# A change to a kernel

A Trainium2 kernel in raw Bass. Each change is traced through the code before it is run; then its result is given, and at the end why.

## The inputs

From the reference program:

~~~python
D_MODEL = 1024
BATCH = 1
SEQ = 512
DEPTH = 1
HEAD_DIM = 64
FOX_HEADS = 8
NSA_HEADS = 8
NSA_KV_GROUPS = 2
NSA_REP = NSA_HEADS // NSA_KV_GROUPS
CMP_BLOCK = 32
CMP_STRIDE = 16
CMP_HIDDEN = 256
SLC_BLOCK = 64
SLC_TOPK = 16
WINDOW = 512
Q_BLOCK = 128
REL_BUCKETS = 32
REL_MAX_DIST = 128
D_FF = 4 * D_MODEL
RMS_EPS = 1e-6
NEG_INF = -1e30
FORCED_SCORE = 1e4
SCALE = HEAD_DIM ** -0.5
FOX_W = FOX_HEADS * HEAD_DIM
NSA_W = NSA_HEADS * HEAD_DIM
KV_W = NSA_KV_GROUPS * HEAD_DIM
IN_SPLITS = (FOX_W, FOX_W, FOX_W, FOX_HEADS,
             NSA_W, KV_W, KV_W, KV_W, KV_W, KV_W, KV_W, 3 * NSA_HEADS,
             D_MODEL, D_MODEL)
IN_WIDTH = sum(IN_SPLITS)
N_META = 16
BLOCK = 128
PAD = BLOCK - N_META
WINDOW_2 = 128
A_HEADS = 8
A_KV_HEADS = 2
A_HEAD_DIM = 64
B_HEADS = 8
B_HEAD_DIM = 64
B_Q_RANK = 256
B_KV_RANK = 128
IDX_HEADS = 4
IDX_DIM = 64
TOPK_MAX = 256
N_BUCKETS = 32
MAX_DISTANCE = 128
TOTAL_HEADS = A_HEADS + B_HEADS
EPS = 1e-6
NEG = -1e30
def setup_inputs(seed=0):
    out = dict(first_inputs(seed))
    for name, value in second_inputs(seed + 1).items():
        if name != "x":
            out[name + "_2"] = value
    return out
def setup_inputs(seed=0):
    import zlib
    import numpy as np
    out = dict(_drawn_inputs(seed))
    spreads = {}
    factors = {'cmp_pe_k': 4.62,
     'b_gates_2': 8.0,
     'q_norm_g_2': 8.0,
     'kv_norm_g_2': 4.542,
     'idx_k_ln_g_2': 4.916,
     'idx_k_ln_b_2': 8.0,
     'sinks_2': 29.869,
     'rel_bias_2': 2.739,
     'ffn_norm_g_2': 3.489}
    for name, (base, spread) in spreads.items():
        noise = np.random.default_rng([zlib.crc32(name.encode()), seed]).standard_normal(out[name].shape)
        drawn = base * np.exp(spread * noise) if base else spread * noise
        out[name] = jnp.asarray(drawn.astype(out[name].dtype))
    for name, factor in factors.items():
        out[name] = (out[name] * factor).astype(out[name].dtype)
    return out
~~~

## The kernel

This version passes the check below. Parts that the changes do not touch are left out, as marked.

~~~python
from contextlib import ExitStack
import numpy as np
import concourse.bass as bass
from concourse import mybir
F = mybir.dt.float32
R = mybir.dt.float32r
BF = mybir.dt.bfloat16
ALU = mybir.AluOpType
ACT = mybir.ActivationFunctionType
AX = mybir.AxisListType
T = 512
NM = 16
TM = T + NM
D = 1024
H = 8
# ... lines 16 to 21 left out
NREP = -3e38
EPS = 1e-6
NOH = 1024
NR_ = 672
# ... lines 26 to 59 left out
def C(fn, *args, **kw):
    return lambda: fn(*args, **kw)
def build(nc, d, out):
    tiles = tile_list()
    with ExitStack() as ctx:
        def sb(name, shape, dt=F):
            return ctx.enter_context(nc.sbuf_tensor(name, shape, dt))
        def sem(name):
            return ctx.enter_context(nc.semaphore(name))
        nds = [0]
        class Queue:
            def __init__(self, name, eng):
                self.eng, self.sem, self.n, self.q, self.seen = eng, sem(name), 0, [], {}
            def wait(self, *toks):
                for tok in toks:
                    if tok is None:
                        continue
                    if isinstance(tok, list):
                        self.wait(*tok)
                        continue
                    s, v = tok
                    if self.seen.get(id(s), 0) < v:
                        self.seen[id(s)] = v
                        self.q.append(lambda s=s, v=v: self.eng.wait_ge(s, v))
            def op(self, fn, *toks, inc=True):
                self.wait(*toks)
                if not inc:
                    self.q.append(fn)
                    return None
                self.n += 1
                self.q.append(lambda: fn().then_inc(self.sem, 1))
                return (self.sem, self.n)
            def dma(self, dst, src, ds, *toks):
                self.wait(*toks)
                if ds is None:
                    nds[0] += 1
                    ds = [sem(f"s_dma{nds[0]}"), 0]
                self.q.append(lambda: self.eng.dma_start(dst, src).then_inc(ds[0], 16))
                ds[1] += 16
                return (ds[0], ds[1])
        PE = Queue("s_pe", nc.tensor)
        DV = Queue("s_dv", nc.vector)
        AC = Queue("s_ac", nc.scalar)
        PL = Queue("s_pl", nc.gpsimd)
        SP = Queue("s_sp", nc.sync)
        pe, dv, ac, pl = nc.tensor, nc.vector, nc.scalar, nc.gpsimd
        def dsem(name):
            return [sem(name), 0]
        Ah, Al = sb("Ah", [128, 8, TM], R), sb("Al", [128, 8, TM], R)
        Bh, Bl = sb("Bh", [128, 8, T], R), sb("Bl", [128, 8, T], R)
        WH = [sb(f"WH{i}", [128, 1024], R) for i in range(SPL)]
        WL = [sb(f"WL{i}", [128, 1024], R) for i in range(SPL)]
        WR = [sb(f"WR{i}", [128, 1024]) for i in range(RAW)]
        XT = sb("XT", [128, 8 * TM])
        AR = sb("AR", [128, 20288])
        CTX = sb("CTX", [128, 2 * T])
# ... lines 116 to 127 stand in the diff
        vals = CST[:, 187:191]
        qn = CST[:, 192:194]
        kvn = CST[:, 194:195]
# ... lines 131 to 139 stand in the diff
        loaded, ready = {}, {}
        st = {"dma": 0, "split": 0, "use": 0, "ns": 0}
        def load_tile():
            j = st["dma"]
            if j >= len(tiles):
                return
            st["dma"] += 1
            s, n = j % RAW, tiles[j][2]
            loaded[j] = SP.dma(WR[s][:, 0:n], d["w"][j, :, 0:n], raw_sem[s], raw_free[s])
        for _ in range(RAW):
            load_tile()
        def split_tile():
# ... lines 152 to 155 left out
            name, _, n, split = tiles[j]
# ... lines 157 to 160 left out
            p = st["ns"] % SPL
            st["ns"] += 1
            hi = AC.op(C(ac.copy, WH[p][:, 0:n], WR[s][:, 0:n]), loaded[j], split_free[p])
            lo = DV.op(C(dv.tensor_tensor, WL[p][:, 0:n], WR[s][:, 0:n], WH[p][:, 0:n].bitcast(F), ALU.subtract),
                       hi, loaded[j], split_free[p])
# ... lines 166 to 171 stand in the diff
            st["use"] += 1
            while st["split"] <= j + (SPL - 1 if tiles[j][3] else 0) and st["split"] < len(tiles):
# ... lines 174 to 179 stand in the diff
            if tiles[j][3]:
                split_free[ready[j][1]] = tok
            else:
                raw_free[j % RAW] = tok
                load_tile()
        def mm(o, l, r, start, stop, *toks, inc=False):
            return PE.op(C(pe.matmul, o, l, r, start=start, stop=stop), *toks, inc=inc)
        def feat(name, src, nk, o, *toks, kmap=None, ncol=T, cols=None, om=None, skip0=0):
            j, p = next_tile(name)
            PE.wait(*toks)
            w = cols or (lambda W, k: W[:, k * 128:(k + 1) * 128])
            sh, sl = src
            for k in range(nk):
                PE.wait(kmap[k] if kmap else None)
                a, b = w(WH[p], k), w(WL[p], k)
                s0, e = k == 0, k == nk - 1
                mm(o, a, sh(k, 0, T), s0, False)
                mm(o, a, sl(k, 0, T), False, False)
                last = mm(o, b, sh(k, 0, T), False, e, inc=e)
            if om is not None:
                for k in range(nk):
                    a, b = w(WH[p], k), w(WL[p], k)
                    s0, e = k == 0, k == nk - 1
                    mm(om, a, sh(k, T, TM), s0, False)
                    mm(om, a, sl(k, T, TM), False, False)
                    last = mm(om, b, sh(k, T, TM), False, e, inc=e)
            tile_done(j, last)
# ... lines 207 to 272 stand in the diff
        NQ = AR[:, 8192:10240].rearrange("p (a t) -> p a t", a=4)
        KS = AR[:, 10240:11264].rearrange("p (g t) -> p g t", g=2)
        KW = AR[:, 11264:12288].rearrange("p (g t) -> p g t", g=2)
        V2 = AR[:, 12288:13312].rearrange("p (a t) -> p a t", a=4)
        FG = AR[:, 13312:13440].rearrange("p (a t) -> p a t", a=4)
        BC = AR[:, 13440:14432].rearrange("p (a h n) -> p a h n", a=4, h=H)
        MK = AR[:, 14432:14944]
        EB = [AR[:, 14944 + 528 * i:15472 + 528 * i] for i in range(2)]
        PB = [AR[:, 16000 + 528 * i:16528 + 528 * i] for i in range(2)]
        PTB = [AR[:, 17056 + 640 * i:17696 + 640 * i] for i in range(2)]
        OB = [AR[:, 18336 + 512 * i:18848 + 512 * i] for i in range(2)]
        OT = AR[:, 19360:19872]
        SM = AR[:, 19872:20288]
# ... lines 286 to 316 left out
        def toep(dst, c0, base, width, *toks):
            tk = []
            for a in range(8):
                src = bass.AP(tensor=d["scr"].tensor, offset=c0 * 16 * NR_ + base - 16 * a,
                              ap=[[NR_ - 1, 16], [16 * NR_, H], [1, width]])
                tk.append(PL.dma(dst[16 * a:16 * a + 16, :, :], src, None, *toks))
            return tk
        bf_tok = toep(BFX, 0, 143, T, g_tok, done)
        arena_tok = [done, last, gt, g_tok]
        AC.wait(done)
        DV.wait(done)
        nb = [0]
        def pb():
            nb[0] += 1
            return nb[0] % 2
# ... lines 332 to 340 left out
        def tokmajor(name, widths, n, ks, mt=False, banks=(0, 1, 2, 3), mbank=None):
            k = 0
            for q, cnt in enumerate(ks):
                j, p = next_tile(name)
                for a in range(4):
                    PE.wait(free[banks[a]])
                    for kk in range(cnt):
                        kx = k + kk
                        PE.wait(hk[kx])
# ... lines 350 to 355 left out
                if mt:
                    PE.wait(free[mbank])
                    for kk in range(cnt):
                        kx = k + kk
                        PE.wait(hk[kx])
# ... lines 361 to 378 left out
        LF = OB[0][0:8, :]
        LT = OB[1][0:8, :]
# ... lines 381 to 383 left out
        t1 = DV.op(C(dv.tensor_scalar, LF, bank(4)[0:8, :], bfor, None, ALU.add), last, arena_tok)
        free[4] = t1
        t2 = DV.op(C(dv.scalar_tensor_tensor, out=LT, in0=LF, scalar=-1.0, in1=LF, op0=ALU.mult, op1=ALU.max), t1)
        t3 = AC.op(C(ac.activation, LT, LT, ACT.Exp, scale=-1.0), t2)
        t3 = AC.op(C(ac.activation, LT, LT, ACT.Ln, bias=1.0), t3)
        t4 = DV.op(C(dv.scalar_tensor_tensor, out=LF, in0=LF, scalar=0.0, in1=LT, op0=ALU.min,
                                                   op1=ALU.subtract), t3)
        t4 = DV.op(C(dv.memset, LT, 1.0), t4)
        ct_tok = DV.op(C(dv.tensor_tensor_scan, CTX[0:8, 0:T], LT, LF, 0.0, ALU.mult, ALU.add), t4)
        cn_tok = DV.op(C(dv.tensor_scalar, CTX[0:8, T:2 * T], CTX[0:8, 0:T], -1.0, None, ALU.mult), ct_tok)
        t1 = AC.op(C(ac.activation, GT, FG[:, :, 8:32].rearrange("p a (h b) -> p a h b", h=H), ACT.Tanh,
                                         scale=0.5), fg_tok)
# ... lines 396 to 401 left out
        for i in range(2):
            b = pb()
            t = feat("kv", hA, 8, bank(b), free[b])
            X = XKV[i]
# ... lines 406 to 413 left out
        for i, X in ((0, KS), (1, KW)):
# ... lines 415 to 429 left out
        UU = OT
        for i, name in ((0, "w1k"), (1, "w1v")):
            PE.wait([free[b] for b in (2, 3, 4, 5)], ks_tok[1], kv_all, c2_tok)
# ... lines 433 to 498 left out
        def group(qT, kTf, bias, blocks, Vf, extra, toks, vtoks, done):
# ... lines 500 to 505 left out
            for h in range(H):
                u = {}
                def scores(h=h, u=u):
# ... lines 509 to 512 left out
                    PE.wait([free[2], free[3]] if wide else free[b], toks)
# ... lines 514 to 531 left out
                def turn(h=h, u=u):
# ... lines 533 to 536 left out
                    PE.wait([free[4], free[5]] if big else free[b], u["x"])
# ... lines 538 to 550 left out
                    c0, c1 = 128 * first, 128 * nslot
# ... lines 552 to 556 left out
                def values(h=h, u=u):
                    PE.wait(u["tk"], vtoks, free[ob] if h == 0 else None)
                    o = bank(ob)[:, 64 * h:64 * h + 64]
                    for m, (c, w) in enumerate(blocks):
                        pv = mm(o, u["pt"][0:w, 128 * m:128 * m + 128], Vf(h, m), m == 0, m == nslot - 1,
                                inc=m == nslot - 1)
# ... lines 563 to 568 left out
        def finish(pv, x, ob, gs, o, mult, toks, first=True, tmp=None):
            t = DV.op(C(dv.reciprocal, rcp[gs], rsm[gs]), x)
            if mult is not None:
                t = DV.op(C(dv.tensor_tensor, rcp[gs], rcp[gs], mult, ALU.mult), t, toks)
            dst = o if first else tmp
            t = DV.op(C(dv.tensor_tensor,
                dst.rearrange("p (h d) -> p h d", h=H), bank(ob).rearrange("p (h d) -> p h d", h=H),
                rcp[gs][:, :].rearrange("p (h u) -> p h u", u=1).to_broadcast([128, H, HD]), ALU.mult), t, pv, toks)
            free[ob] = t
            gfree[gs] = t
            if not first:
                t = DV.op(C(dv.tensor_tensor, o, o, tmp, ALU.add), t)
            return t
        def to_B(o, qt, k0, tok, b):
# ... lines 583 to 585 left out
            hi = Bh[:, k0:k0 + 4, 128 * qt:128 * qt + 128]
            lo = Bl[:, k0:k0 + 4, 128 * qt:128 * qt + 128]
            src = bank(b).rearrange("p (a c) -> p a c", a=4)
# ... lines 589 to 592 left out
        b_tok = []
# ... lines 594 to 597 left out
        for qt in range(4):
# ... lines 599 to 603 left out
            def done(pv, x, ob, gs, qt=qt):
# ... lines 605 to 616 left out
        ON = [FQ[:, 2, :], FQ[:, 3, :], FK[:, 0, :], FK[:, 1, :]]
        alld_tok = [(PE.sem, PE.n), (DV.sem, DV.n)]
        onf = [None] * 4
        for qt in range(4):
# ... lines 621 to 626 left out
            PE.wait(free[2], free[3], kc_tok, nq_tok)
            for h in range(H):
                last = mm(bank(2 + h % 2)[:, 31 * (h // 2):31 * (h // 2) + 31], nqh(h)[:, q0:q0 + 128],
                          kcT[64 * (h % 2):64 * (h % 2) + 64, 31 * (h // 4):31 * (h // 4) + 31], True, True,
                          inc=h == H - 1)
# ... lines 632 to 645 left out
            PE.wait(free[4], free[5], x)
# ... lines 647 to 654 left out
            PE.wait(tk, vc_tok, free[ob])
# ... lines 656 to 662 left out
        for qt in range(4):
            q0 = 128 * qt
            for br, KX, v0 in ((1, KS, 0), (2, KW, 128)):
                def done(pv, x, ob, gs, qt=qt, br=br):
                    onf[qt] = t = finish(pv, x, ob, gs, ON[qt], GT[:, qt, :, br], [onf[qt], gate_tok], first=False,
                                         tmp=OT2[br - 1])
                    def turn_out():
                        _, bt = to_B(ON[qt], qt, 4, t, qt % 2)
                        b_tok.append(bt)
                    if br == 2:
                        later.append([3, turn_out])
                group(lambda h, q0=q0: nqh(h)[:, q0:q0 + 128],
                      lambda h, a, b, KX=KX: KX[64 * (h % 2):64 * (h % 2) + 64, h // 4, a:b],
                      lambda h, q0=q0: BFX[:, h, 384 - q0:512], [(128 * m, 128) for m in range(qt + 1)],
# ... lines 677 to 683 stand in the diff
            gf, tf = [None] * 4, [None] * 4
            mt = []
            ga, gb, br, wo, bg = names
            for i in range(8):
                tt = []
                for w, nm in ((0, ga), (1, gb)):
# ... lines 690 to 692 left out
                    if bg is None:
                        t1 = AC.op(C(ac.activation, G[sl], bank(b), ACT.Tanh, scale=0.5), t, gf[sl])
# ... lines 695 to 698 left out
                    t2 = PL.op(C(pl.tensor_scalar, G[sl], G[sl], 0.5, 0.5, ALU.mult, ALU.add), t1)
# ... lines 700 to 702 left out
                PE.wait(free[bb[0]], free[bb[1]], bt)
# ... lines 704 to 718 left out
                t = DV.op(C(dv.tensor_tensor, M[:, i, :], T1[s0], T1[s0 + 1], ALU.add),
                          tf[s0], tf[s0 + 1])
                tf[s0] = tf[s0 + 1] = t
                mt.append(t)
            pe_done = last
            km = {}
            for k in range(8):
                km[k] = split_to(Ah[:, k, 0:T], Al[:, k, 0:T], M[:, k, :], mt[k], pe_done)
            xt = []
# ... lines 728 to 745 stand in the diff
                b = pb()
                t = feat("f1", hA, 8, bank(b), free[b], kmap=hk if q == 0 else None)
                sl = 2 * (i % 4)
                free[b] = t1 = AC.op(C(ac.activation, RT[sl], bank(b), ACT.Relu), t, rf[sl])
                t2 = DV.op(C(dv.tensor_tensor, RT[sl + 1], RT[sl], RT[sl], ALU.mult), t1, rf[sl + 1])
                rf[sl] = t2
                km[i] = split_to(Bh[:, i, :], Bl[:, i, :], RT[sl + 1], t2, pe_b)
                rf[sl + 1] = km[i]
# ... lines 754 to 775 stand in the diff
        def v3(o, a, n):
            return AR[:, o:o + a * n].rearrange("p (a t) -> p a t", a=a)
        AQ = v3(0, 4, 512)
        QB = v3(2048, 4, 512)
        KB = v3(4096, 4, TM)
        VB = v3(6208, 4, 512)
        VBm = AR[0:NM, 8256:8768]
        BA = v3(8768, 8, 256)
        AK = v3(10816, 2, TM)
        AV = v3(11872, 4, 128)
        AVm = AR[0:NM, 12384:12512]
        IQ = v3(12512, 2, 512)
        IK = AR[:, 13536:14064]
        SCo = [14064, 14208, 14480, 14880]
        SCw = [144, 272, 400, 528]
        SMK = AR[:, 14064 + 1344:14064 + 1344 + 672].bitcast(BF)
        so = [0, 144, 416, 816]
        base = 14064 + 1344 + 672
        EB = [AR[:, base + 528 * i:base + 528 * i + 528] for i in range(2)]
        PB = [AR[:, base + 1056 + 528 * i:base + 1056 + 528 * i + 528] for i in range(2)]
        PTB = [AR[:, base + 2112 + 640 * i:base + 2112 + 640 * i + 640] for i in range(2)]
        OB = [AR[:, base + 3392:base + 3904], CTX[:, 0:512]]
        OT = CTX[:, 512:1024]
        SM = AR[:, base + 3904:20288]
        nmx = [SM[:, 8 * i:8 * i + 8] for i in range(4)]
        rsm = [SM[:, 32 + 8 * i:40 + 8 * i] for i in range(4)]
        rcp = [SM[:, 64 + 8 * i:72 + 8 * i] for i in range(4)]
# ... lines 803 to 859 stand in the diff
        n_ = [0]
        for qt in (3, 2, 1, 0):
            w = SCw[qt]
            S = AR[:, SCo[qt]:SCo[qt] + w]
            tk = None
            for h in range(4):
# ... lines 866 to 868 left out
                PE.wait(free[b], free[b + 1], iq_tok, ik_tok)
                hb = 64 * (h % 2)
                for c0, c1 in ([(0, w)] if w <= T else [(0, T), (T, w)]):
# ... lines 872 to 876 left out
                if h == 0:
                    tk = DV.op(C(dv.scalar_tensor_tensor, out=S[:, w - 144:w], in0=rl[s][:, w - 144:w],
                                 scalar=IW[:, qt, 0:1], in1=CS2[:, 128:272], op0=ALU.mult, op1=ALU.add),
                               t1, iw_tok, c2_tok)
                    if w > 144:
                        tk = DV.op(C(dv.tensor_scalar, S[:, 0:w - 144], rl[s][:, 0:w - 144], IW[:, qt, 0:1], None,
                                     ALU.mult), t1)
                else:
                    tk = DV.op(C(dv.scalar_tensor_tensor,
                        out=S, in0=rl[s][:, 0:w], scalar=IW[:, qt, h:h + 1], in1=S,
# ... lines 887 to 892 stand in the diff
        t1 = DV.op(C(dv.tensor_copy, ckr[:, 0:T], bank(b)), t)
        free[b] = t1
        t1 = DV.op(C(dv.tensor_copy, ckr[:, T:TM], bank(4)[:, 0:NM]), t)
        free[4] = t1
        bqr = VB[:, 0:2, :]
        for i in range(2):
# ... lines 899 to 921 stand in the diff
        t2 = DV.op(C(dv.tensor_copy, AK[64:128, 1, NM:TM], bank(b)[64:128, :]), t)
        free[b] = t2
# ... lines 924 to 934 stand in the diff
            PE.wait(free[b], bq2[0], bq2[1])
            for k in range(2):
                a, c = WH[p][:, 512 * k + 128 * i:512 * k + 128 * i + 128], WL[p][:, 512 * k + 128 * i:512 * k + 128 * i + 128]
                mm(bank(b), a, Bh[:, k, :], k == 0, False)
                mm(bank(b), a, Bl[:, k, :], False, False)
                last = mm(bank(b), c, Bh[:, k, :], False, k == 1, inc=k == 1)
            free[b] = qb_tok = evac(QB[:, i, :], bank(b), 0.125, last, eng=AC)
# ... lines 942 to 945 left out
        PE.wait(ck2[0])
        for i in range(4):
            b = pb()
            a, c = WH[p][:, 128 * i:128 * i + 128], WL[p][:, 128 * i:128 * i + 128]
            for o, x0, x1, bb in ((bank(b), 0, T, b), (bank(4)[:, 0:NM], T, TM, 4)):
                PE.wait(free[bb])
# ... lines 952 to 956 left out
        for a in range(5):
            b = pb()
            np_ = 128 if a < 4 else NM
            c0 = 128 * a if a < 4 else T
            wa, wb = WH[p][:, 512:1024], WL[p][:, 512:1024]
            PE.wait(free[b])
            mm(bank(b)[0:np_, :], ckh[:, c0:c0 + np_], wa, True, False)
            mm(bank(b)[0:np_, :], ckl[:, c0:c0 + np_], wa, False, False)
            last = mm(bank(b)[0:np_, :], ckh[:, c0:c0 + np_], wb, False, True, inc=True)
            free[b] = vb_tok = evac(VB[:, a, :] if a < 4 else VBm, bank(b)[0:np_, :], 1.0, last)
        tile_done(j, last)
        ckb_tok = last
        al_tok = [(e.sem, e.n) for e in (PE, DV, AC)]
        efree = [al_tok, al_tok]
        pfree = [al_tok, al_tok]
        ptfree = [al_tok, al_tok]
        gfree = [None] * 4
        obf = [al_tok, al_tok]
        aqh, qbh = NH_(AQ), NH_(QB)
# ... lines 976 to 992 stand in the diff
                                                               ALU.is_gt, ALU.mult), rounds[qt])
        for qt in range(4):
            q0 = 128 * qt
            kst = 0 if qt == 0 else q0 - 112
            if qt == 0:
                blocks = [(0, NM), (NM, 128)]
# ... lines 999 to 1005 left out
            def done(pv, x, ob, gs, qt=qt):
# ... lines 1007 to 1026 left out
        for qt in range(4):
# ... lines 1028 to 1030 left out
            def ext2(h, c0, c1, qt=qt):
                return [(IDB[:, :], SMK[:, so[qt] + c0:so[qt] + c1])]
            def done(pv, x, ob, gs, qt=qt):
                O = OB[qt % 2]
                t = finish(pv, x, ob, gs, O, None, obf[qt % 2])
                def turn_out():
                    obf[qt % 2], bt = to_B(O, qt, 4, t, qt % 2)
                    b_tok.append(bt)
                later.append([3, turn_out])
            group(lambda h, q0=q0: qbh(h)[:, q0:q0 + 128], lambda h, a, b: kbh(h)[:, a:b],
                  lambda h, q0=q0: BBX[:, h, 384 - q0:TM], blocks,
# ... lines 1042 to 1054 stand in the diff
                b = 2 * (i % 2)
                tg = feat("fg", hA, 8, bank(b), free[b], kmap=hk if ci == 0 else None)
                tu = feat("fu", hA, 8, bank(b + 1), free[b + 1])
                sl = 2 * (i % 4)
                t1 = AC.op(C(ac.activation, RT[sl], bank(b), ACT.Tanh, scale=0.5), tg, rf[sl])
                t2 = DV.op(C(dv.scalar_tensor_tensor,
                    out=RT[sl], in0=RT[sl], scalar=1.0, in1=bank(b), op0=ALU.add, op1=ALU.mult), t1, tg)
                free[b] = t2
                t3 = DV.op(C(dv.scalar_tensor_tensor,
                    out=RT[sl + 1], in0=RT[sl], scalar=0.5, in1=bank(b + 1), op0=ALU.mult, op1=ALU.mult),
                    t2, tu, rf[sl + 1])
                free[b + 1] = rf[sl] = t3
                km[i] = split_to(Bh[:, i, :], Bl[:, i, :], RT[sl + 1], t3, pe_b)
                rf[sl + 1] = km[i]
# ... lines 1069 to 1082 stand in the diff
            for q, reg in ((SP, block.sync), (PE, block.tensor), (DV, block.vector), (AC, block.scalar),
                           (PL, block.gpsimd)):
                def run(e, q=q):
                    for fn in q.q:
                        fn()
                reg(run)
def columns(w, c0, n=128):
    k = w.shape[0] // 128
    return w[:, c0:c0 + n].reshape(k, 128, n).transpose(1, 0, 2).reshape(128, k * n)
def rows(w, k0, nk):
# ... lines 1093 to 1104 left out
def layout(a):
# ... lines 1106 to 1115 left out
    for j, (name, i, n, _) in enumerate(tiles):
        if name in col:
            w, c0 = col[name]
# ... lines 1119 to 1168 left out
    cs2 = np.zeros((128, 296), np.float32)
# ... lines 1170 to 1183 left out
def kernel(**inputs):
# ... lines 1185 to 1189 left out
    d["scr"] = nc.dram_tensor("scr_tmp", (24, 16, NR_), F, kind="Internal").ap()
    d["x2"] = nc.dram_tensor("x2_tmp", (128, 8, T), F, kind="Internal").ap()
# ... lines 1192 to 1196 left out
~~~

## The check

Each version is built for the chip and then run in the instruction-level simulator with its race detector on. The run must end, and the outputs must be finite and agree with the reference within bounds. A version can fail by a data race, a semaphore race, a deadlock, NaN or inf, wrong values, a read of memory that it has not written, or a refusal by the build. The simulator fills memory that was never written with NaN and refuses most reads of bytes that still belong to an earlier tile.

## Change 1, to the kernel above

~~~diff
--- before.py
+++ after.py
@@ -116,12 +116,13 @@
         CS2 = sb("CS2", [128, 416])
         CST = sb("CST", [128, 196])
         ONE = sb("ONE", [128, 1])
+        NS = sb("NS", [128, 24])
         IDB = sb("IDB", [128, 128], BF)
         PSA = ctx.enter_context(nc.psum_tensor("PSA", [128, 8, 512], F))
         PSF = PSA[:, :, :].rearrange("p b c -> p (b c)")
         def bank(i):
             return PSA[:, i, :]
-        ident, ones = CST[:, 0:128], ONE[:, 0:1].to_broadcast([128, 128])
+        ident = CST[:, 0:128]
         gv = [CST[:, 128 + 8 * i:136 + 8 * i] for i in range(6)]
         one_h = CST[0:8, 178:186]
         bfor = CST[0:8, 186:187]
@@ -131,9 +132,10 @@
         c_tok = SP.dma(CST[:, :], d["cst"], None)
         c2_tok = PL.dma(CS2[:, 0:416], d["cs1"], None)
         one_tok = DV.op(C(dv.memset, ONE[:, :], 1.0))
+        idb_tok = DV.op(C(dv.memset, NS[:, :], 1.0))
         idb_tok = DV.op(C(dv.tensor_copy, IDB[:, :], ident), c_tok)
         x3 = XT[:, :].rearrange("p (k t) -> p k t", k=8)
-        x_tok = SP.dma(x3[:, :, 0:T], d["xT"], None)
+        x_tok = [SP.dma(x3[:, 2 * k:2 * k + 2, 0:T], d["xT"][:, 2 * k:2 * k + 2, :], None) for k in range(4)]
         raw_sem = [dsem(f"s_raw{i}") for i in range(RAW)]
         raw_free = [None] * RAW
         split_free = [None] * SPL
@@ -166,6 +168,10 @@
             raw_free[s] = [hi, lo]
             ready[j] = ([hi, lo], p, None)
             load_tile()
+        idle_dv = []
+        def run_idle(n):
+            for _ in range(min(n, len(idle_dv))):
+                idle_dv.pop(0)()
         def next_tile(name):
             j = st["use"]
             assert tiles[j][0] == name, (tiles[j], name)
@@ -174,6 +180,7 @@
                 if st["split"] > j and not (tiles[st["split"]][3] and tiles[j][3]):
                     break
                 split_tile()
+            run_idle(10)
             PE.wait(ready[j][0])
             return j, ready[j][1]
         def tile_done(j, tok):
@@ -207,66 +214,106 @@
             return last
         hA = (lambda k, a, b: Ah[:, k, a:b], lambda k, a, b: Al[:, k, a:b])
         hB = (lambda k, a, b: Bh[:, k, a:b], lambda k, a, b: Bl[:, k, a:b])
-        def barrier():
-            toks = [(e.sem, e.n) for e in (PE, DV, AC, PL) if e.n]
-            for e in (PE, DV, AC, PL):
-                e.wait(*toks)
-            return toks
+        def queued():
+            return [(e.sem, e.n) for e in (PE, DV, AC, PL) if e.n]
         free = [None] * 8
-        def rms(X, nk, width, n, gcol, put, xtok, tmp, b0, b1, dst=None):
-            sq = [tmp[:, 0:TM], tmp[:, TM:2 * TM]]
-            sqf = [None, None]
-            st_tok = None
-            for k in range(nk):
-                a = AC.op(C(ac.activation, sq[k % 2][:, 0:width], X(k), ACT.Square),
-                          xtok(k), sqf[k % 2])
-                last = mm(bank(b0)[:, 0:min(width, T)], ones, sq[k % 2][:, 0:min(width, T)], k == 0, k == nk - 1,
-                          a, free[b0], one_tok, inc=True)
+        class Norm:
+            def __init__(self, X, nk, width, n, gcol, put, tmp, b0, b1, dst=None, held=None):
+                self.X, self.nk, self.width, self.n, self.gcol, self.put = X, nk, width, n, gcol, put
+                self.tmp, self.b0, self.b1, self.dst = tmp, b0, b1, dst
+                self.acc = [tmp[:, 0:TM], tmp[:, TM:2 * TM]]
+                self.sq = [tmp[:, 2 * TM:3 * TM], tmp[:, 3 * TM:4 * TM]]
+                self.hb = [tmp[:, 4 * TM:5 * TM], tmp[:, 5 * TM:6 * TM]]
+                self.held = held if held is not None else {}
+                self.sqf, self.at, self.xt = [None, None], [None, None], {}
+            def stat(self, k, *toks):
+                W, s = slice(0, self.width), k % 2
+                self.xt[k] = list(toks)
+                dst = self.acc[k] if k < 2 else self.sq[s][:, W]
+                dst = dst[:, W] if k < 2 else dst
+                a = AC.op(C(ac.activation, dst, self.X(k), ACT.Square), *toks,
+                          self.sqf[s] if k >= 2 else self.held.get("acc"))
+                if k >= 2:
+                    q, e = (PL, pl) if s == 0 else (DV, dv)
+                    a = q.op(C(e.tensor_tensor, self.acc[s][:, W], self.acc[s][:, W], self.sq[s][:, W], ALU.add), a,
+                             self.at[s])
+                    self.sqf[s] = a
+                self.at[s] = a
+            def finish(self):
+                self.sums()
+                return self.scale()
+            def sums(self):
+                width, b0 = self.width, self.b0
+                na = (width + 127) // 128
+                PE.wait(self.at[0], self.at[1], free[b0], one_tok, idb_tok)
+                for a in range(na):
+                    c0, c1 = 128 * a, min(128 * a + 128, width)
+                    m = min(self.nk, 2)
+                    for i in range(m):
+                        last = mm(bank(b0)[0:c1 - c0, a:a + 1], self.acc[i][:, c0:c1], ONE[:, 0:1], i == 0, i == m - 1,
+                                  inc=True)
+                self.held["acc"] = last
+                v, r, u = NS[:, 0:na], NS[:, 8:8 + na], NS[:, 16:16 + na]
+                pieces = [(slice(0, 128), slice(0, width // 128))]
+                if width % 128:
+                    pieces.append((slice(0, width % 128), slice(na - 1, na)))
+                t = self.held.get("ns")
+                for ps, cs in pieces:
+                    t = DV.op(C(dv.tensor_scalar, v[ps, cs], bank(b0)[ps, cs], 1.0 / self.n, EPS, ALU.mult, ALU.add),
+                              last, t)
+                free[b0] = t
+                t1 = AC.op(C(ac.activation, r, v, ACT.Ln), t)
+                t1 = AC.op(C(ac.activation, r, r, ACT.Exp, scale=-0.5), t1)
+                t2 = DV.op(C(dv.tensor_tensor, u, r, r, ALU.mult), t1)
+                t2 = DV.op(C(dv.scalar_tensor_tensor, out=u, in0=u, scalar=-0.5, in1=v, op0=ALU.mult, op1=ALU.mult), t2)
+                t2 = DV.op(C(dv.scalar_tensor_tensor, out=r, in0=u, scalar=1.5, in1=r, op0=ALU.add, op1=ALU.mult), t2)
+                self.t2, self.r, self.na = t2, r, na
+            def scale(self):
+                width, b0, b1, t2, r, na = self.width, self.b0, self.b1, self.t2, self.r, self.na
+                PE.wait(t2, free[b0], free[b1] if width > T else None, c_tok)
+                for a in range(na):
+                    n = min(128, width - 128 * a)
+                    o = bank(b0)[:, 128 * a:128 * a + n] if a < 4 else bank(b1)[:, 0:n]
+                    last = mm(o, r[0:n, a:a + 1].to_broadcast([n, 128]), ident[0:n, 0:n], True, True, inc=True)
+                self.held["ns"] = last
                 if width > T:
-                    last = mm(bank(b1)[:, 0:width - T], ones, sq[k % 2][:, T:width], k == 0, k == nk - 1,
-                              free[b1], inc=True)
-                sqf[k % 2] = last
-            v, r, u = tmp[:, 2 * TM:3 * TM], tmp[:, 3 * TM:4 * TM], tmp[:, 4 * TM:5 * TM]
-            pieces = [(b0, 0, min(width, T))] + ([(b1, T, width)] if width > T else [])
-            for b, lo, hi in pieces:
-                st_tok = DV.op(C(dv.tensor_scalar,
-                    v[:, lo:hi], bank(b)[:, 0:hi - lo], 1.0 / n, EPS, ALU.mult, ALU.add), last)
-                free[b] = st_tok
-            W = slice(0, width)
-            t1 = AC.op(C(ac.activation, r[:, W], v[:, W], ACT.Ln), st_tok)
-            t1 = AC.op(C(ac.activation, r[:, W], r[:, W], ACT.Exp, scale=-0.5), t1)
-            t2 = DV.op(C(dv.tensor_tensor, u[:, W], r[:, W], r[:, W], ALU.mult), t1)
-            t2 = DV.op(C(dv.scalar_tensor_tensor, out=u[:, W], in0=u[:, W], scalar=-0.5, in1=v[:, W],
-                                                       op0=ALU.mult, op1=ALU.mult), t2)
-            t2 = DV.op(C(dv.scalar_tensor_tensor, out=r[:, W], in0=u[:, W], scalar=1.5, in1=r[:, W],
-                                                       op0=ALU.add, op1=ALU.mult), t2)
-            hb = [tmp[:, 5 * TM:6 * TM], tmp[:, 6 * TM:7 * TM]]
-            hf = [None, None]
-            for k in range(nk):
-                t = DV.op(C(dv.scalar_tensor_tensor,
-                    out=dst(k) if dst else hb[k % 2][:, W], in0=X(k), scalar=gcol[:, k:k + 1], in1=r[:, W],
-                    op0=ALU.mult, op1=ALU.mult), t2, hf[k % 2], c_tok, xtok(k))
-                hf[k % 2] = put(k, hb[k % 2][:, W], t)
-            return hf
+                    assert b1 == b0 + 1
+                RB = PSF[:, b0 * 512:b0 * 512 + width]
+                W = slice(0, width)
+                hf = self.held.setdefault("hf", [None, None])
+                for k in range(self.nk):
+                    t = DV.op(C(dv.scalar_tensor_tensor, out=self.dst(k) if self.dst else self.hb[k % 2][:, W],
+                                in0=self.X(k), scalar=self.gcol[:, k:k + 1], in1=RB, op0=ALU.mult, op1=ALU.mult),
+                              last, hf[k % 2] if not self.dst else None, self.xt[k])
+                    h = self.put(k, self.hb[k % 2][:, W], t)
+                    if not self.dst:
+                        hf[k % 2] = h
+                free[b0] = t
+                if width > T:
+                    free[b1] = t
+                return h
         def split_to(hi, lo, src, tok, *toks):
             a = AC.op(C(ac.copy, hi, src), tok, *toks)
             b = DV.op(C(dv.tensor_tensor, lo, src, hi.bitcast(F), ALU.subtract), a)
             return [a, b]
         hk = {}
-        def norm_to_A(width, gcol, xtok, *waits):
-            AC.wait(*waits)
-            DV.wait(*waits)
+        def put_A(width):
             def put(k, src, t):
                 hk[k] = split_to(Ah[:, k, 0:width], Al[:, k, 0:width], src, t)
                 return hk[k]
-            tmp = AR[:, 0:7 * TM]
-            rms(lambda k: x3[:, k, 0:width], 8, width, float(D), gcol, put, xtok, tmp, 0, 1)
-            return [hk[7][0], hk[7][1]]
+            return put
+        NT = AR[:, 8192:8192 + 6 * TM]
+        held = {}
+        def norm_to_A(width, gcol):
+            return Norm(lambda k: x3[:, k, 0:width], 8, width, float(D), gcol, put_A(width), NT, 0, 1, held=held)
         def evac(o, i, scale, tok, *toks, eng=None):
             if eng is AC:
                 return AC.op(C(ac.activation, o, i, ACT.Copy, scale=scale), tok, *toks)
             return DV.op(C(dv.tensor_scalar, o, i, scale, None, ALU.mult), tok, *toks)
-        done = norm_to_A(T, gv[0], lambda k: [x_tok, c_tok])
+        nrm = norm_to_A(T, gv[0])
+        for k in range(8):
+            nrm.stat(k, x_tok[k // 2])
+        done = nrm.finish()
         FQ, FK = AR[:, 0:2048].rearrange("p (a t) -> p a t", a=4), AR[:, 2048:4096].rearrange("p (a t) -> p a t", a=4)
         FV = AR[:, 4096:6144].rearrange("p (a t) -> p a t", a=4)
         XKV = [AR[:, 6144 + 1024 * i:7168 + 1024 * i].rearrange("p (g t) -> p g t", g=2) for i in range(2)]
@@ -677,7 +724,7 @@
                       lambda h, m, v0=v0: V2[:, m, v0 + 64 * (h // 4):v0 + 64 * (h // 4) + 64], None,
                       [nq_tok, ks_tok[0], ks_tok[1]], [v2_tok], done)
         flush()
-        def merge(names, brsrc, xtok, bt):
+        def merge(names, brsrc, xtok, bt, nrm):
             M = AR[:, 0:4096].rearrange("p (k t) -> p k t", k=8)
             G = [AR[:, 4096 + 512 * i:4608 + 512 * i] for i in range(4)]
             T1 = [AR[:, 6144 + 512 * i:6656 + 512 * i] for i in range(4)]
@@ -728,18 +775,29 @@
             for i in range(8):
                 b = pb()
                 t = feat(wo, hA, 8, bank(b), free[b], kmap=km if i == 0 else None)
+                if i:
+                    nrm.stat(i - 1, xt[i - 1])
                 free[b] = t1 = DV.op(C(dv.tensor_tensor, x3[:, i, 0:T], bank(b), x3[:, i, 0:T], ALU.add),
                                      t, xtok)
                 xt.append(t1)
+            nrm.stat(7, xt[7])
+            nrm.finish()
             return xt
-        toks = barrier()
+        toks = queued()
         x_tok = PL.dma(x3[:, :, 0:T], d["xT"], None, toks)
-        xt = merge(("ga", "gb", "br", "wo", None), hB, x_tok, b_tok)
-        toks = barrier()
-        norm_to_A(T, gv[1], lambda k: [xt[k]], toks)
+        meta_tok = PL.dma(x3[:, :, T:TM], d["meta"], None)
+        c2_tok = PL.dma(CS2[:, 0:296], d["cs2"], None)
+        xt = merge(("ga", "gb", "br", "wo", None), hB, x_tok, b_tok, norm_to_A(T, gv[1]))
         RT = [AR[:, 4096 + 512 * i:4608 + 512 * i] for i in range(8)]
         rf = [None] * 8
         pe_b = None
+        nx = norm_to_A(TM, gv[2])
+        def put_x(k, src, t):
+            xt[k] = t
+            nx.stat(k, t, meta_tok)
+            return t
+        nrm = Norm(lambda k: x3[:, k, 0:T], 8, T, float(D), gv[5], put_x, NT, 0, 1, dst=lambda k: x3[:, k, 0:T],
+                   held=held)
         for q in range(4):
             km = {}
             for i in range(8):
@@ -754,22 +812,16 @@
             for i in range(8):
                 b = pb()
                 t = feat("f2", hB, 8, bank(b), free[b], kmap=km if i == 0 else None)
+                if q == 3 and i:
+                    nrm.stat(i - 1, xt[i - 1])
                 free[b] = xt[i] = DV.op(C(dv.tensor_tensor, x3[:, i, 0:T], bank(b), x3[:, i, 0:T],
                                                                           ALU.add), t)
             pe_b = t
-        toks = barrier()
-        nx = rms(lambda k: x3[:, k, 0:T], 8, T, float(D), gv[5], lambda k, src, t: t, lambda k: [xt[k]],
-                 AR[:, 0:7 * TM], 0, 1, dst=lambda k: x3[:, k, 0:T])
-        xt = [nx[1]] * 8
-        if d.get("x1") is not None:
-            dbg = PL.dma(d["x1"], x3[:, :, 0:T], None, xt)
-            DV.wait(dbg)
-        toks = barrier()
-        c2_tok = PL.dma(CS2[:, 0:296], d["cs2"], None, toks)
+        nrm.stat(7, xt[7])
+        nrm.finish()
         bg_tok = DV.op(C(dv.tensor_scalar, CS2[:, 280:296], CS2[:, 280:296], 0.5, None, ALU.mult), c2_tok)
-        meta_tok = PL.dma(x3[:, :, T:TM], d["meta"], None, toks)
-        x2_tok = PL.dma(d["x2"], x3[:, :, 0:T], None, xt)
-        hend = norm_to_A(TM, gv[2], lambda k: [xt[k], meta_tok], toks)
+        x2_tok = PL.dma(d["x2"], x3[:, :, 0:T], None, list(xt))
+        hend = nx.finish()
         kc0 = dict(hk)
         DV.wait(hend)
         AC.wait(hend)
@@ -803,57 +855,50 @@
         IW = SM[:, 96:112].rearrange("p (a t) -> p a t", a=4)
         mx8 = [SM[:, 112 + 8 * i:120 + 8 * i] for i in range(4)]
         BBX = XT[:, :].rearrange("p (h t) -> p h t", h=H)
-        ba_tok = toep(BA, 8, 399, 256, toks, hend)
+        ba_tok = toep(BA, 8, 399, 256, hend)
         bb_tok = toep(BBX, 16, 127, TM, hend, x2_tok)
         t = tokmajor("ik", None, 196, (5, 3), mt=True, mbank=4)
-        IN_ = OB[0]
-        ikn = [EB[0][:, 128 * i:128 * i + 128] for i in range(4)] + [EB[1][:, 0:128]]
-        st6 = SM[:, 144:144 + 30].rearrange("p (a s) -> p a s", a=5)
-        mv = SM[:, 176:186].rearrange("p (a s) -> p a s", a=5)
-        rs = SM[:, 186:196].rearrange("p (a s) -> p a s", a=5)
-        PE.wait(t)
-        for a in range(5):
-            b, np_ = a, (128 if a < 4 else NM)
-            B = bank(b)
-            if a < 4:
-                t1 = DV.op(C(dv.tensor_copy, AV[:, a, :], B[:, 0:128]), t)
-                t1 = DV.op(C(dv.tensor_scalar, IW[:, a, :], B[:, 192:196], 0.0625, None, ALU.mult), t)
-            else:
-                t1 = DV.op(C(dv.tensor_copy, AVm, B[0:NM, 0:128]), t)
-            av_tok = iw_tok = t1
-            x_ = ikn[a][0:np_, 64:128]
-            t1 = DV.op(C(dv.tensor_copy, x_, B[0:np_, 128:192]), t)
-            free[b] = t1
-            m = mv[0:np_, a, :]
-            r_ = rs[0:np_, a, :]
-            c_ = ikn[a][0:np_, 0:64]
-            t2 = DV.op(C(dv.tensor_reduce, m[:, 0:1], x_, AX.X, ALU.add), t1)
-            t2 = DV.op(C(dv.tensor_scalar, m[:, 0:1], m[:, 0:1], -1.0 / 64, None, ALU.mult), t2)
-            t2 = DV.op(C(dv.tensor_scalar, x_, x_, m[:, 0:1], None, ALU.add), t2)
-            t2 = AC.op(C(ac.activation, c_, x_, ACT.Square, accum_out=m[:, 1:2]), t2)
-            t2 = DV.op(C(dv.tensor_scalar, m[:, 1:2], m[:, 1:2], 1.0 / 64, EPS, ALU.mult, ALU.add), t2)
-            t3 = AC.op(C(ac.activation, r_[:, 0:1], m[:, 1:2], ACT.Ln), t2)
-            t3 = AC.op(C(ac.activation, r_[:, 0:1], r_[:, 0:1], ACT.Exp, scale=-0.5), t3)
-            t3 = DV.op(C(dv.tensor_tensor, r_[:, 1:2], r_[:, 0:1], r_[:, 0:1], ALU.mult), t3)
-            t3 = DV.op(C(dv.scalar_tensor_tensor, out=r_[:, 1:2], in0=r_[:, 1:2], scalar=-0.5,
-                                                                  in1=m[:, 1:2], op0=ALU.mult, op1=ALU.mult), t3)
-            t3 = DV.op(C(dv.scalar_tensor_tensor, out=r_[:, 0:1], in0=r_[:, 1:2], scalar=1.5,
-                                                                  in1=r_[:, 0:1], op0=ALU.add, op1=ALU.mult), t3)
-            t4 = DV.op(C(dv.scalar_tensor_tensor,
-                out=x_, in0=x_, scalar=r_[:, 0:1], in1=CS2[0:np_, 0:64], op0=ALU.mult, op1=ALU.mult), t3, c2_tok)
-            t4 = DV.op(C(dv.tensor_tensor, x_, x_, CS2[0:np_, 64:128], ALU.add), t4)
-            t4 = DV.op(C(dv.tensor_copy, c_, x_), t4)
-            last = PE.op(C(pe.transpose,
-                bank(5)[:, 128 * (a % 4):128 * (a % 4) + np_] if a < 4 else bank(6)[:, 0:NM],
-                ikn[a][0:np_, :], ident[0:np_, 0:np_]), t4, free[5], free[6])
-        ik_tok = DV.op(C(dv.tensor_copy, IK[:, NM:TM], bank(5)), last)
-        free[5] = ik_tok
-        ik_tok = DV.op(C(dv.tensor_copy, IK[:, 0:NM], bank(6)[:, 0:NM]), last)
-        free[6] = ik_tok
+        LN = AR[:, base:base + 640].rearrange("p (a d) -> p a d", a=5)
+        mv, mq = SM[:, 144:149], SM[:, 152:157]
+        r1_, r2_ = SM[:, 160:165], SM[:, 168:173]
+        x_, c_ = LN[:, :, 64:128], LN[:, :, 0:64]
+        def wide5(v):
+            return v.rearrange("p (a u) -> p a u", u=1).to_broadcast([128, 5, 64])
+        t0 = DV.op(C(dv.memset, LN[:, 4, :], 0.0), queued())
+        t1 = DV.op(C(dv.tensor_copy, LN[:, 0:4, 64:128], PSA[:, 0:4, 128:192]), t)
+        t1 = DV.op(C(dv.tensor_copy, LN[0:NM, 4, 64:128], PSA[0:NM, 4, 128:192]), t, t0)
+        iw_tok = DV.op(C(dv.tensor_scalar, IW[:, :, :], PSA[:, 0:4, 192:196], 0.0625, None, ALU.mult), t)
+        AC.op(C(ac.copy, AV[:, :, :], PSA[:, 0:4, 0:128]), t, iw_tok)
+        av_tok = AC.op(C(ac.copy, AVm, PSA[0:NM, 4, 0:128]), t, iw_tok)
+        for b in range(5):
+            free[b] = [iw_tok, av_tok]
+        t2 = DV.op(C(dv.tensor_reduce, mv, x_, AX.X, ALU.add), t1)
+        t2 = DV.op(C(dv.tensor_scalar, mv, mv, -1.0 / 64, None, ALU.mult), t2)
+        t2 = DV.op(C(dv.tensor_tensor, x_, x_, wide5(mv), ALU.add), t2)
+        t3 = DV.op(C(dv.tensor_tensor, c_, x_, x_, ALU.mult), t2)
+        t3 = DV.op(C(dv.tensor_reduce, mq, c_, AX.X, ALU.add), t3)
+        t3 = DV.op(C(dv.tensor_scalar, mq, mq, 1.0 / 64, EPS, ALU.mult, ALU.add), t3)
+        t3 = AC.op(C(ac.activation, r1_, mq, ACT.Ln), t3)
+        t3 = AC.op(C(ac.activation, r1_, r1_, ACT.Exp, scale=-0.5), t3)
+        t3 = DV.op(C(dv.tensor_tensor, r2_, r1_, r1_, ALU.mult), t3)
+        t3 = DV.op(C(dv.scalar_tensor_tensor, out=r2_, in0=r2_, scalar=-0.5, in1=mq, op0=ALU.mult, op1=ALU.mult), t3)
+        t3 = DV.op(C(dv.scalar_tensor_tensor, out=r1_, in0=r2_, scalar=1.5, in1=r1_, op0=ALU.add, op1=ALU.mult), t3)
+        t4 = DV.op(C(dv.tensor_tensor, x_, x_, wide5(r1_), ALU.mult), t3)
+        for c0, op in ((0, ALU.mult), (64, ALU.add)):
+            t4 = DV.op(C(dv.tensor_tensor, x_, x_, CS2[:, c0:c0 + 64].rearrange("p (u d) -> p u d", u=1).to_broadcast(
+                [128, 5, 64]), op), t4, c2_tok)
+        ln_tok = DV.op(C(dv.tensor_copy, c_, x_), t4)
         for i in range(2):
-            b = pb()
+            b = 5 + i
             t = feat("iq", hA, 8, bank(b), free[b])
             free[b] = iq_tok = evac(IQ[:, i, :], bank(b), 1.0, t, eng=AC)
+        PE.wait(ln_tok, free[0], free[1])
+        for a in range(5):
+            np_ = 128 if a < 4 else NM
+            last = PE.op(C(pe.transpose, PSF[:, 128 * a:128 * a + np_], LN[0:np_, a, :], ident[0:np_, 0:np_]))
+        ik_tok = DV.op(C(dv.tensor_copy, IK[:, NM:TM], bank(0)), last)
+        ik_tok = DV.op(C(dv.tensor_copy, IK[:, 0:NM], bank(1)[:, 0:NM]), last)
+        free[0] = free[1] = ik_tok
         sc_tok = [None] * 4
         rl = [PB[0], PB[1]]
         rlf = [None, None]
@@ -887,6 +932,17 @@
                         op0=ALU.mult, op1=ALU.add), t1, tk)
                 rlf[s] = tk
             sc_tok[qt] = tk
+        rounds = {qt: sc_tok[qt] for qt in range(4)}
+        def topk_max(qt):
+            S = AR[:, SCo[qt]:SCo[qt] + SCw[qt]]
+            rounds[qt] = DV.op(C(dv.max, mx8[qt], S), rounds[qt])
+        def topk_drop(qt):
+            S = AR[:, SCo[qt]:SCo[qt] + SCw[qt]]
+            rounds[qt] = DV.op(C(dv.match_replace, S, mx8[qt], S, NREP), rounds[qt])
+        for _ in range(16):
+            for fn in (topk_max, topk_drop):
+                for qt in (3, 2, 1, 0):
+                    idle_dv.append(lambda fn=fn, qt=qt: fn(qt))
         b = pb()
         t = feat("bkv", hA, 8, bank(b), free[b], free[4], om=bank(4)[:, 0:NM])
         ckr = PTB[0][:, 0:TM]
@@ -899,23 +955,20 @@
             b = pb()
             t = feat("bq", hA, 8, bank(b), free[b])
             free[b] = bq_tok = DV.op(C(dv.tensor_copy, bqr[:, i, :], bank(b)), t)
-        tmpn = AR[:, 0:7 * TM]
+        tmpn = AR[:, 0:6 * TM]
         ck2 = {}
         def put_ck(k, src, tt):
             ck2[0] = split_to(Bh[:, 2:4, :].rearrange("p a t -> p (a t)")[:, 0:TM],
                               Bl[:, 2:4, :].rearrange("p a t -> p (a t)")[:, 0:TM], src, tt)
             return ck2[0]
-        r1 = rms(lambda k: ckr, 1, TM, 128.0, kvn, put_ck, lambda k: [t1], tmpn, 0, 1)
-        PE.wait(r1)
-        AC.wait(ck2[0])
-        DV.wait(ck2[0])
+        nk_ = Norm(lambda k: ckr, 1, TM, 128.0, kvn, put_ck, tmpn, 6, 7, held=held)
+        nk_.stat(0, t1)
+        nk_.sums()
         bq2 = {}
         def put_bq(k, src, tt):
             bq2[k] = split_to(Bh[:, k, :], Bl[:, k, :], src, tt)
             return bq2[k]
-        rms(lambda k: bqr[:, k, :], 2, T, 256.0, qn, put_bq, lambda k: [bq_tok], tmpn, 0, 1)
-        AC.wait(bq2[1])
-        DV.wait(bq2[1])
+        nq_ = Norm(lambda k: bqr[:, k, :], 2, T, 256.0, qn, put_bq, tmpn, 6, 7, held=held)
         b = pb()
         t = feat("ak", hA, 8, bank(b), free[b], free[4], om=bank(4)[:, 0:NM])
         t1 = DV.op(C(dv.tensor_copy, AK[0:64, 0, NM:TM], bank(b)[0:64, :]), t)
@@ -924,11 +977,17 @@
         t1 = DV.op(C(dv.tensor_copy, AK[0:64, 0, 0:NM], bank(4)[0:64, 0:NM]), t)
         t2 = DV.op(C(dv.tensor_copy, AK[64:128, 1, 0:NM], bank(4)[64:128, 0:NM]), t)
         free[4] = t2
+        nk_.scale()
+        nq_.stat(0, bq_tok)
+        nq_.stat(1, bq_tok)
+        nq_.sums()
         ak_tok = [t2, PL.dma(AK[64:128, 0, :], AK[0:64, 0, :], None, t1), PL.dma(AK[0:64, 1, :], AK[64:128, 1, :], None, t2)]
         for i in range(4):
             b = pb()
             t = feat("aq", hA, 8, bank(b), free[b])
-            free[b] = aq_tok = evac(AQ[:, i, :], bank(b), 0.125, t, bq2[1], eng=AC)
+            if i == 0:
+                nq_.scale()
+            free[b] = aq_tok = evac(AQ[:, i, :], bank(b), 0.125, t, bq2[1], ck2[0], eng=AC)
         j, p = next_tile("uq")
         for i in range(4):
             b = pb()
@@ -976,17 +1035,7 @@
         kbh = NH_(KB)
         b_tok = []
         DV.wait(ba_tok, bb_tok)
-        rounds = {qt: sc_tok[qt] for qt in range(4)}
-        def topk_round(last):
-            for qt in (3, 2, 1, 0):
-                S = AR[:, SCo[qt]:SCo[qt] + SCw[qt]]
-                t1 = DV.op(C(dv.max, mx8[qt], S), rounds[qt])
-                rounds[qt] = t1
-            for qt in (3, 2, 1, 0):
-                S = AR[:, SCo[qt]:SCo[qt] + SCw[qt]]
-                rounds[qt] = DV.op(C(dv.match_replace, S, mx8[qt], S, NREP), rounds[qt])
-        for i in range(16):
-            topk_round(i == 15)
+        run_idle(len(idle_dv))
         for qt in range(4):
             S = AR[:, SCo[qt]:SCo[qt] + SCw[qt]]
             sm_tok = DV.op(C(dv.tensor_scalar, SMK[:, so[qt]:so[qt] + SCw[qt]], S, -2e38, NEG,
@@ -1042,13 +1091,15 @@
                   lambda h, m: VBm[:, 64 * h:64 * h + 64] if m == 0 else VB[:, m - 1, 64 * h:64 * h + 64],
                   ext2, [qb_tok, kb_tok, sm_tok, bb_tok, idb_tok], [vb_tok], done)
         flush()
-        toks = barrier()
+        toks = queued()
         x_tok = PL.dma(x3[:, :, 0:T], d["x2"], None, toks, x2_tok)
-        xt = merge(("ga2", "gb2", "br2", "wo2", CS2[:, 280:296]), hB, x_tok, b_tok)
-        toks = barrier()
-        norm_to_A(T, gv[3], lambda k: [xt[k]], toks)
+        xt = merge(("ga2", "gb2", "br2", "wo2", CS2[:, 280:296]), hB, x_tok, b_tok, norm_to_A(T, gv[3]))
         rf = [None] * 8
         pe_b = None
+        def put_out(k, src, t):
+            return (SP, PL)[k % 2].dma(out[k, :, :], src, outs[k % 2], t)
+        outs = [dsem("s_out0"), dsem("s_out1")]
+        nrm = Norm(lambda k: x3[:, k, 0:T], 8, T, float(D), gv[4], put_out, NT, 0, 1, held=held)
         for ci, n in enumerate(SIZES2):
             km = {}
             for i in range(n):
@@ -1069,14 +1120,13 @@
             for i in range(8):
                 b = pb()
                 t = feat("fd", hB, n, bank(b), free[b], kmap=km if i == 0 else None)
+                if ci == 2 and i:
+                    nrm.stat(i - 1, xt[i - 1])
                 free[b] = xt[i] = DV.op(C(dv.tensor_tensor, x3[:, i, 0:T], bank(b), x3[:, i, 0:T],
                                                                           ALU.add), t)
             pe_b = t
-        toks = barrier()
-        def put_out(k, src, t):
-            return PL.dma(out[k, :, :], src, outs[k % 2], t)
-        outs = [dsem("s_out0"), dsem("s_out1")]
-        rms(lambda k: x3[:, k, 0:T], 8, T, float(D), gv[4], put_out, lambda k: [xt[k]], AR[:, 0:7 * TM], 0, 1)
+        nrm.stat(7, xt[7])
+        nrm.finish()
         PL.wait((outs[0][0], outs[0][1]), (outs[1][0], outs[1][1]))
         assert st["use"] == len(tiles)
         with nc.Block() as block:
~~~

### Trace

1. Hunks in order.
   - `NS` [128,24] is added and set to 1.0; `ones` is dropped; x is loaded by four DMAs.
   - `idle_dv`/`run_idle(10)` go into `next_tile`.
   - `barrier`/`rms` become `queued`/`Norm`: accumulators, squares and `hb` in `NT` = AR 8192:11360, statistics as columns of bank b0.
   - `merge`, f2 and fd take `nrm.stat` calls; barriers go; the meta and cs2 loads move before the first merge.
   - The ik layer norm is batched in `LN` = AR[base:base+640]; iq uses banks 5 and 6, the transposes banks 0 and 1.
   - Top-k becomes 128 queued DV closures.
   - ck/bq norms use AR 0:3168 and banks 6, 7. Output DMAs alternate SP and PL.

2. `sums`, width 528: na = 5. Block 0 has lhsT `acc[i][:, 0:128]` and rhs `ONE`, giving bank(b0)[0:128, 0:1]. Block 4 is `acc[i][:, 512:528]`, giving rows 0:16 of column 4. Does a later `start` damage an earlier column? The Trainium skill's PSUM page says `first_mm` clears bits over the bank × quadrants written, not data. Each column's two matmuls are adjacent, so the pair is finished before the next clear. For `nk_`, m = 1 and start and stop coincide.

3. Is column 4 of `v` defined on rows 16:128? The pieces write `v[0:128, 0:4]` and `v[0:16, 4:5]`; the other rows hold 1.0 from `dv.memset, NS[:, :], 1.0`. Ln, Exp and the Newton step are finite there. The memset's token name is overwritten by the IDB copy, but that copy is later on the DV counter and PE waits `idb_tok`. The first DV write to `v` waits that PE's `last`, so the order stands.

4. `scale`: lhsT r[0:n, a] broadcast to [n,128], rhs `ident[0:n, 0:n]`, so out[m,c] = r[c], the wanted row. Block 4 goes to bank b1 columns 0:16; `RB` spans 528 contiguous PSF columns. The DV operation has one PSUM tensor input, as VectorE allows. PE waits `free[b0]`, set after the reads of the statistics. The scaling reads all precede `free[b0] = t`. `r` is reused only after `held["ns"]`.

5. `stat` by hand. k = 0, 1 write the accumulators after `held["acc"]`. k = 2 squares into sq[0], PL adds into acc[0]; k = 3 uses DV and acc[1]; k = 7 ends on DV. `sqf` guards the squares and `at` the sums. A new Norm starts with `sqf` None: can it overwrite a square still being read? The former readers feed `at`, PE waits both, and AC waits that PE token at k = 0 through `held["acc"]`. The line `self.held["acc"] = last` closes it.

6. Interleaved norms: `put_x` calls `nx.stat` inside `nrm.scale`. By then `nrm.sums` has set `held["acc"]`. The in-place x3 write by DV follows all eight squares through `at` and PE. `nx.stat(k, t, meta_tok)` reads 528 columns, both parts waited. The lists `nrm.xt` and outer `xt` are distinct objects. x2's DMA waits `list(xt)`, now the normalised tokens.

7. The removed barrier before merge 1: x's load waits `queued()`; the meta and cs2 loads follow on the same PL queue, behind those waits. CS2's earlier readers are in the queued tokens. The printed first merge passes `bg` as None; some merge lines are left out. G's writes by AC wait `t` of a gate feat, later in PE's queue than the group matmuls, which complete in program order. M's and T1's former contents are likewise consumed before; T1's writer is not printed.

8. Does NT hit live data in merge? NQ/KS/KW, and later the end of VB and VBm/BA/AK, overlap 8192:11360. `stat(0, xt[0])` comes after a wo feat on PE, behind every group matmul, and after a DV token later than all group DV work. In the other direction, BA's DMA waits `hend`, the last AC and DV readers of `hb`; the squares and sums finished before it.

9. The removed waits on Ah: `put_A` has no PE wait. Its source token follows `scale`'s PE token, and that follows all wo or f2 feats reading Ah. RT (4096:8192) no longer shares space with the norm. Its first AC write waits an f1 feat that waited `hk`, after M's consumers.

10. Layer norm: the memset of LN[:,4,:] waits `queued()`, so the EB bytes are free; rows 16:128 of block 4 are zero, variance EPS, finite. DV copies of PSA banks 0–4 wait `t`. AC copies wait `iw_tok`, the last DV access of those banks, so the two engines do not meet in a bank. `free[0..4]` hold both tokens and `wait` recurses into lists. Both halves of LN are written before the transposes: c_ by the square and then by `ln_tok`. Four transposes fill bank 0 and one fills bank 1 columns 0:16; the IK offsets NM:TM and 0:NM match. Then `free[0] = free[1] = ik_tok`, the later copy. The size-one broadcasts give [128,5,64].

11. Top-k: 16 × (4 max + 4 drop) = 128 closures. bkv, two bq, ak, four aq, uq and the tile after it give ten `next_tile` calls, 100 closures; `run_idle(len(idle_dv))` issues the other 28. Each operation waits its own `rounds[qt]`, so max, drop, max stay ordered; S and mx8 are used by nothing else before the SMK writes.

12. ck/bq: AR 0:2112 holds accumulators and squares, 2112:3168 `hb`, over AQ and QB. Is AQ's write early? `nq_.scale()` precedes the first evacuation, which waits `bq2[1], ck2[0]`; both imply the sums have been read. QB's evacuation follows PE's wait on bq2. The ckr and bqr sources survive: PTB and VB are rewritten later. Banks 6 and 7: `free[6]` covers iq's evacuation and each phase. `hf` is shared through `held`.

13. Output: k = 0, 2, 4, 6 on SP with outs[0], odd on PL with outs[1]. A buffer is rewritten after its DMA's count, so one DMA is in flight per semaphore; the final waits ask 64 each. Every token names an earlier emitted operation, so no cycle can form. NS adds 96 bytes per partition; SPL and RAW are left out, so the total cannot be formed.

14. Nothing traced leads to a failure. The riskiest access is `nx.stat` rewriting NT while `nrm.scale` runs, closed by `self.held["acc"] = last` and PE's wait on both `at` tokens. What remains is unseen lines that could still use a removed name, and the SBUF space. The forecast is a pass.

Verdict before the run: it passes the check (chance of passing: 83 in 100).

### Result

The version passed the check.

## Why change 1 passed

A near version failed with a data race:

~~~text
PsumBankConflict: PSUM bank conflict (core 0): DVE READ(PSA) and the earlier Activation READ(PSA) both use PSUM bank 0, partitions 0-31, and nothing orders them: the earlier instruction is Activation instruction #457 and engine DVE is only synchronized with Activation instructions through #456.
Prior Instruction I-13455 : ACT TensorCopy wait:S[s_pe]>=539 out=[dt.float32@AR_set+11872:[[20288, 128], [1, 512]]] in=[dt.float32@PSA_set:[[4096, 128], [512, 4], [1, 128]]]  update:S[s_ac]++1
Current Instruction I-10910 : DVE TensorCopy out=[dt.float32@AR_set+16144:[[20288, 128], [128, 4], [1, 64]]] in=[dt.float32@PSA_set+128:[[4096, 128], [512, 4], [1, 64]]]  update:S[s_dv]++1
~~~

From that version to this one:

~~~diff
--- before.py
+++ after.py
@@ -868,7 +868,7 @@
         t1 = DV.op(C(dv.tensor_copy, LN[:, 0:4, 64:128], PSA[:, 0:4, 128:192]), t)
         t1 = DV.op(C(dv.tensor_copy, LN[0:NM, 4, 64:128], PSA[0:NM, 4, 128:192]), t, t0)
-        a1 = AC.op(C(ac.copy, AV[:, :, :], PSA[:, 0:4, 0:128]), t)
-        av_tok = AC.op(C(ac.copy, AVm, PSA[0:NM, 4, 0:128]), t)
         iw_tok = DV.op(C(dv.tensor_scalar, IW[:, :, :], PSA[:, 0:4, 192:196], 0.0625, None, ALU.mult), t)
+        AC.op(C(ac.copy, AV[:, :, :], PSA[:, 0:4, 0:128]), t, iw_tok)
+        av_tok = AC.op(C(ac.copy, AVm, PSA[0:NM, 4, 0:128]), t, iw_tok)
         for b in range(5):
             free[b] = [iw_tok, av_tok]
~~~

The batched layer norm could most easily have broken where the ScalarE copies of banks 0 to 4 sit beside the VectorE reads of the same banks. All come after the matmul token `t`, and `t` alone does not order VectorE against ScalarE.

The deciding rule stands on the Trainium skill's PSUM page: any two different engines in one bank × 32-partition quadrant collide, ScalarE read with VectorE read included, even at disjoint columns. The message applies the same rule.

In the near version both `ac.copy` lines waited only for `t`. The message names the pair: I-13455, Activation, reading four banks from column 0 into `AR_set+11872` (`AV`), with only `S[s_pe]>=539` as its wait, and I-10910, DVE, reading the same four banks from column 128 into `AR_set+16144` (the `x_` half of `LN`, since `base` is 16080).

In the passing version `iw_tok` is issued first, and both copies carry `t, iw_tok`. VectorE is strict FIFO and `iw_tok` is the third of its three PSUM reads, so its count covers the two `tensor_copy` reads as well. `free[b] = [iw_tok, av_tok]` then makes later matmuls into banks 0 to 4 wait for both engines. This version was not run on a chip.

The trace in hindsight. The forecast was right. Step 10 decided it: it follows the `iw_tok` wait on the ScalarE copies and both tokens in `free[0..4]`. Step 14 nevertheless named `nx.stat` over `NT` as the riskiest access; the near run shows that the bank sharing of step 10 was a real one.

Step 9 is false in "all wo or f2 feats reading Ah": `feat("f2", hB, ...)` reads `Bh` and `Bl`; in that phase `f1` reads `Ah`. Its order still stands, since the f1 matmuls precede f2's on PE. Step 9 is also false in "no longer shares space with the norm": the old norm's `AR[:, 0:7 * TM]` ended at column 3696, so it did not meet `RT` at 4096:8192 either. Step 6 calls `nrm.xt` a list, but `Norm` makes it a dict; it is still distinct from the outer `xt`.

Steps 7 and 11 lean on left-out lines, for `T1`'s writer and the tenth tile. The pass settles step 14's doubts over left-over names and SBUF space.

To carry over. When reads of the same PSUM banks are split between ScalarE and VectorE, check that one engine waits on the other's last read, even where columns are disjoint and both already wait for the matmul.
